# A change to a kernel

A Trainium2 kernel in raw Bass. Each change is traced through the code before it is run; then its result is given, and at the end why.

## The inputs

From the reference program:

~~~python
D_MODEL = 1024
BATCH = 1
SEQ = 512
DEPTH = 1
DEC_BATCH = 8
DEC_SEQ = 8
PAST_LEN = 1024
PAGE_SIZE = 128
N_ATT_HEADS = 16
ATT_HEAD_DIM = 64
N_KV_HEADS = 4
GQA = N_ATT_HEADS // N_KV_HEADS
ATT_WIDTH = N_ATT_HEADS * ATT_HEAD_DIM
KV_WIDTH = 2 * N_KV_HEADS * ATT_HEAD_DIM
BLK = 64
N_SEL = 16
WINDOW = 512
N_BRANCH = 3
Q_BLOCK = 128
N_BUCKETS = 32
MAX_DISTANCE = 128
SSD_HEADS = 16
SSD_HEAD_DIM = 64
SSD_INNER = SSD_HEADS * SSD_HEAD_DIM
SSD_GROUPS = 2
SSD_STATE = 128
CONV_W = 4
CONV_DIM = SSD_INNER + 2 * SSD_GROUPS * SSD_STATE
CHUNK = 128
D_MIX = ATT_WIDTH + SSD_INNER
D_FF = 2816
IN_SPLITS = (ATT_WIDTH, KV_WIDTH, KV_WIDTH, KV_WIDTH, N_BRANCH * N_ATT_HEADS, SSD_INNER, CONV_DIM, SSD_HEADS)
D_IN = ATT_WIDTH + 3 * KV_WIDTH + N_BRANCH * N_ATT_HEADS + SSD_INNER + CONV_DIM + SSD_HEADS
EPS = 1e-6
kernel_name = 'hymba_nsa_ssd_macaron_step'
~~~

The reference program's inputs, by name, type and shape:

~~~text
x_prompt: float32 [1, 512, 1024]
x_sample: float32 [8, 8, 1024]
cache_cmp_kv: float32 [1, 80, 128, 4, 2, 64]
cache_slc_kv: float32 [1, 80, 128, 4, 2, 64]
cache_win_kv: float32 [1, 8, 512, 4, 2, 64]
state_ssm: float32 [1, 8, 16, 64, 128]
state_conv: float32 [1, 8, 3, 1536]
page_table: int32 [8, 8]
rel_table: float32 [32, 16]
ffn1_pre: float32 [1, 1024]
ffn1_post: float32 [1, 1024]
ffn1_w_in: float32 [1, 1024, 5632]
ffn1_w_out: float32 [1, 2816, 1024]
mix_pre: float32 [1, 1024]
mix_post: float32 [1, 1024]
w_in: float32 [1, 1024, 5184]
w_out: float32 [1, 2048, 1024]
att_out_norm: float32 [1, 1024]
cmp_pe: float32 [1, 64, 2, 64]
w_cmp: float32 [1, 64, 2, 64, 64]
conv_w: float32 [1, 4, 1536]
conv_b: float32 [1, 1536]
dt_bias: float32 [1, 16]
a_log: float32 [1, 16]
d_skip: float32 [1, 16]
ssd_norm: float32 [1, 1024]
ffn2_pre: float32 [1, 1024]
ffn2_post: float32 [1, 1024]
ffn2_w_in: float32 [1, 1024, 5632]
ffn2_w_out: float32 [1, 2816, 1024]
~~~

## The kernel

This version passes the check below. Parts that the changes do not touch are left out, as marked.

~~~python
from contextlib import ExitStack
import numpy as np
import concourse.bass as bass
from concourse import mybir
F32 = mybir.dt.float32
I32 = mybir.dt.int32
F32R = mybir.dt.float32r
ALU = mybir.AluOpType
ACT = mybir.ActivationFunctionType
AXX = mybir.AxisListType.X
D_MODEL, SEQ, DEC_BATCH, DEC_SEQ, PAST_LEN, PAGE = 1024, 512, 8, 8, 1024, 128
N_HEADS, HD, N_KV, GQA = 16, 64, 4, 4
ATT_WIDTH, KV_WIDTH = 1024, 512
BLK, WINDOW, N_BUCKETS, MAX_DISTANCE = 64, 512, 32, 128
# ... lines 15 to 20 left out
P = 128
NS = DEC_BATCH * DEC_SEQ
T = SEQ + NS
TILES = [(i * P, P) for i in range(SEQ // P)] + [(SEQ, NS)]
# ... lines 25 to 27 left out
PAGES = PAST_LEN // PAGE
ALL_PAGES = DEC_BATCH * PAGES
# ... lines 30 to 32 left out
XP = XP_S + DEC_BATCH * XP_RUN
# ... lines 34 to 54 left out
def constants():
# ... lines 56 to 66 left out
    block = (2 * (order % PAGES) + order // PAGES).astype(np.float32)
# ... lines 68 to 71 left out
    rows[:NS, 2, :DEC_BATCH] = np.arange(NS)[:, None] // DEC_SEQ == np.arange(DEC_BATCH)[None, :]
    return {"c_hot": hot, "c_squares": squares, "c_rows": rows}
IDENT, TRI, ONES, BTRI, BONES, GROUP = range(6)
def turns(eng, first, count):
    yield 0
    with eng.Fori(1, count if first else count - 1) as i:
        yield i
    if not first:
        yield count - 1
def known(i):
    return isinstance(i, int)
# ... lines 83 to 97 left out
def build(nc, io, out):
    with ExitStack() as ctx:
# ... lines 100 to 120 left out
        kc_all = sb("kc_all", [P, 2, 2, ALL_PAGES])
# ... lines 122 to 127 left out
        arena = sb("arena", [P, AW])
# ... lines 129 to 131 left out
        PS = ctx.enter_context(nc.psum_tensor("PS", [P, 8, 512], F32))
        def at(o, *dims):
            n = int(np.prod(dims))
            assert o + n <= AW, (o, n)
            v = arena[:, o:o + n]
            if len(dims) == 1:
                return v
            names = "abcd"[:len(dims)]
            return v.rearrange("p (" + " ".join(names) + ") -> p " + " ".join(names),
                               **{c: d for c, d in zip(names[1:], dims[1:])})
        ident = sq6[:, IDENT, :]
        scr_r = nc.dram_tensor("scr_r", (N_HEADS, LEN_R), F32)
        scr_o = nc.dram_tensor("scr_o", (N_BRANCH, NS, ATT_WIDTH), F32)
# ... lines 145 to 150 left out
        def setup():
# ... lines 152 to 165 left out
            def load_pages(eng, first, count):
                with eng.Fori(0, count) as j:
                    page = eng.value_load(page_sb[0:1, bass.ds(j + first, 1)], min_val=0, max_val=N_POOL - 1)
                    eng.dma_start(pg[:, bass.ds((j + first) * 512, 512)],
                                  cache[bass.ds(page, 1), :, :].rearrange("a p n -> (a p) n")).then_inc(ld_p, 16)
# ... lines 171 to 179 left out
            with nc.Block() as block:
                @block.sync
                def _(sp):
# ... lines 183 to 190 left out
                    sp.dma_start(xnat[0:NS, 4, :], io["x_sample"].rearrange("b t d -> (b t) d")).then_inc(ld, 16)
# ... lines 192 to 196 left out
                    for half in range(2):
                        for odd in range(2):
                            sp.dma_start(kc_all[64 * odd:64 * odd + 64, :, half, :],
# ... lines 200 to 207 left out
                def _(act):
                    with nc.allow_non_contiguous_dma(reason="rows of 256 bytes; small vectors spread over partitions"):
# ... lines 210 to 222 left out
                        for k, name in enumerate(["dt_bias", "a_log"]):
                            h = io[name]
                            act.dma_start(small[:, k, :], bass.AP(h.tensor, 0, [[0, P], [1, SSD_HEADS]])).then_inc(s_small, 16)
                        for half in range(2):
                            act.dma_start(small[half * 64:half * 64 + 64, 3, 0:8],
                                          bass.AP(io["d_skip"].tensor, half, [[0, 64], [2, 8]])).then_inc(s_small, 16)
# ... lines 229 to 249 left out
                def _(pe):
# ... lines 251 to 282 left out
                    for q in range(4):
                        pe.wait_ge(ld_w[q % 2], 32 * (q // 2 + 1))
                        for j in range(QD):
                            c, d = (QD * q + j) // 64, (QD * q + j) % 64
                            rhs = bass.AP(pg.tensor, pg.offset + c * 64 + d, [pg.ap[0], [P, NCOL]])
# ... lines 288 to 347 left out
        class Norm:
            def __init__(self, tag, src):
                self.src = src
                self.sq, self.acc, self.tot, self.root, self.r = (sem(tag + n) for n in ("_sq", "_acc", "_tot", "_root", "_rstd"))
            def square(self, act, k):
                if k >= 3:
                    act.wait_ge(self.acc, k - 2)
                act.activation(sqr[:, k % 2, :] if k else sacc[:, :], self.src[:, k, :], ACT.Square,
# ... lines 356 to 373 left out
        def project_out(tag, w, kc, x, y, o_round, o_raw, gain, source=None, beside=None):
# ... lines 375 to 381 left out
            with nc.Block() as block:
                @block.sync
                def _(sp):
                    for m in turns(sp, True, KD):
                        for s in range(2):
                            if not known(m):
                                sp.wait_ge(s_l[s], m)
                            sp.dma_start(raw[s], wv[:, s * kp:(s + 1) * kp, bass.ds(m * P, P)]).then_inc(land[s], 16)
# ... lines 390 to 392 left out
                def _(pe):
                    for i in turns(pe, True, KD // 2):
                        for c in range(2):
                            m = 2 * i + c
                            for s in range(2):
                                pe.wait_ge(s_l[s], m + 1)
                                if s == 0 and not (known(m) and m < 2):
                                    pe.wait_ge(ev, m - 1)
                                for k in range(kp):
                                    if source is not None and known(m) and m == 0:
# ... lines 403 to 407 left out
                def _(act):
                    def round_piece(s, m):
                        act.wait_ge(land[s], (m + 1) * 16)
                        if not (known(m) and m == 0):
                            act.wait_ge(mm[s], m)
                        act.copy(ws[s].h, raw[s]).then_inc(s_h[s], 1)
                    for s in range(2):
                        round_piece(s, 0)
                    if source is not None:
                        for k in range(kc):
                            act.copy(x.h[:, k, :], source[:, k, :]).then_inc(s_src_h, 1)
# ... lines 419 to 454 left out
        def copies(sp, m):
            sp.dma_start(scr_t.ap()[bass.ds(2 * m, 2), :, :], scr_r.ap()[bass.ds(2 * m, 2), FIRST_T:FIRST_T + LEN_T].unsqueeze(1)
                         .to_broadcast([2, P, LEN_T])).then_inc(s_tables, 16)
            sp.dma_start(out["s_win_kv"][0, bass.ds(m, 1), 0:WINDOW - DEC_SEQ].rearrange("b t h c d -> b t (h c d)"),
                         io["cache_win_kv"][0, bass.ds(m, 1), DEC_SEQ:WINDOW].rearrange("b t h c d -> b t (h c d)")).then_inc(s_out, 16)
        def ffn(tag, w_in, w_out, pre, post, beside=None):
# ... lines 461 to 473 left out
            with nc.Block() as block:
                @block.sync
                def _(sp):
                    for c in turns(sp, True, KF):
                        for side in range(2):
                            if not known(c):
                                sp.wait_ge(s_l[side], c)
                            sp.dma_start(raw[side], wv[:, :, bass.ds(c * P + side * D_FF, P)]).then_inc(land[side], 16)
                @block.tensor
                def _(pe):
                    nrm.total(pe)
                    for i in turns(pe, True, KF // 2):
                        for j in range(2):
                            c = 2 * i + j
                            for side in range(2):
                                pe.wait_ge(s_l[side], c + 1)
                                if side == 0 and not (known(c) and c < 2):
                                    pe.wait_ge(s_prod, c - 1)
                                for k in range(KD):
                                    if known(c) and c == 0 and side == 0:
# ... lines 494 to 497 left out
                def _(act):
                    def round_piece(side, c):
                        act.wait_ge(land[side], (c + 1) * 16)
                        if not (known(c) and c == 0):
                            act.wait_ge(mm[side], c)
                        act.copy(ws[side].h, raw[side]).then_inc(s_h[side], 1)
# ... lines 504 to 508 left out
                    for k in range(KD):
                        act.wait_ge(s_x, k + 1)
                        act.copy(x.h[:, k, :], xt[k % 3]).then_inc(s_xh, 1)
                    for i in turns(act, False, KF // 2):
                        for j in range(2):
                            c = 2 * i + j
                            last = known(c) and c == KF - 1
# ... lines 516 to 522 left out
                            act.copy(h.h[:, bass.ds(c, 1), :].rearrange("p a n -> p (a n)"), tmp[j]).then_inc(s_hh, 1)
                @block.vector
                def _(dve):
# ... lines 526 to 544 left out
                    for i in turns(dve, False, KF // 2):
                        for j in range(2):
                            c = 2 * i + j
                            last = known(c) and c == KF - 1
# ... lines 549 to 552 left out
                            if not known(c) or c >= 2:
# ... lines 554 to 558 left out
                            row = bass.ds(c, 1)
# ... lines 560 to 564 left out
        O_OT = 0
        O_Q = O_OT + 16 * T
        O_NAT = O_Q + 8 * T
# ... lines 568 to 575 left out
        def mixer_in():
# ... lines 577 to 581 left out
            def load_q(sp, pair, g):
                for e in range(2):
                    sp.dma_start(raw[pair][:, :, 64 * e:64 * e + 64],
                                 w_in[:, :, bass.ds((8 * pair + 4 * e + g) * 64, 64)]).then_inc(land_q[pair], 16)
# ... lines 586 to 590 left out
            with nc.Block() as block:
                @block.sync
                def _(sp):
# ... lines 594 to 604 left out
                    for br in range(3):
# ... lines 606 to 608 left out
                        if br < 2:
                            sdst = [out["s_cmp_kv"], out["s_slc_kv"]][br]
                            sp.dma_start(sdst.rearrange("a b t h c d -> (a b t) (h c d)"), nat[0:NS, br, 4, :]).then_inc(s_out, 16)
                        else:
                            for b in range(DEC_BATCH):
                                sp.dma_start(out["s_win_kv"][0, b, WINDOW - DEC_SEQ:WINDOW].rearrange("t h c d -> t (h c d)"),
                                               nat[b * 8:b * 8 + 8, 2, 4, :]).then_inc(s_out, 16)
                    outs[0] += 3 + 2 + 8 + DEC_BATCH
# ... lines 617 to 638 left out
                def _(act):
# ... lines 640 to 642 left out
                    for k in range(KD):
                        act.wait_ge(s_xn, k + 1)
                        act.copy(xh.h[:, k, :], xn[:, k, :]).then_inc(s_h, 1)
                    u = 0
                    for br in range(3):
                        for i, (t0, n) in enumerate(TILES):
                            act.wait_ge(mm, u + 1)
                            act.copy(nat[0:n, br, i, :], PS[0:n, u % 4, :]).then_inc(ev, 1)
                            u += 1
                @block.vector
                def _(dve):
# ... lines 654 to 664 left out
                    dve.tensor_copy(gdt[0:NS, 4, :], PS[0:NS, 6, 256:320]).then_inc(s_ev2, 1)
# ... lines 666 to 671 left out
            with nc.Block() as block:
                @block.sync
                def _(sp):
                    with nc.allow_non_contiguous_dma(reason="rows of 256 bytes"):
                        with sp.Fori(1, GQA) as g:
# ... lines 677 to 679 left out
                    with sp.Fori(0, NC) as i:
                        for s in range(2):
                            sp.wait_ge(s_l[s], i + GQA)
                            sp.dma_start(raw[s], w_in[:, :, bass.ds(COL_Z + (2 * i + s) * P, P)]).then_inc(land[s], 16)
                @block.tensor
                def _(pe):
                    def chunk(s, n):
                        pe.wait_ge(s_l[s], n + 1)
                        if not (known(n) and n == 0):
# ... lines 689 to 692 left out
                    for g in turns(pe, True, GQA):
# ... lines 694 to 699 left out
                    with pe.Fori(0, NC) as i:
# ... lines 701 to 703 left out
                def _(act):
                    act.dma_start(stn, io["state_conv"].rearrange("a b w n -> (a b w) n")).then_inc(s_in, 16)
                    def round_piece(s, n, land_sem, value):
                        act.wait_ge(land_sem, value)
                        if not (known(n) and n == 0):
                            act.wait_ge(mm[s], n)
                        act.copy(ws[s].h, raw[s]).then_inc(s_h[s], 1)
                    for g in turns(act, True, GQA):
                        for s in range(2):
                            round_piece(s, g, land_q[s], (g + 1) * 32)
                    with act.Fori(0, NC) as i:
# ... lines 715 to 717 left out
                def _(dve):
# ... lines 719 to 724 left out
                    with dve.Fori(0, GQA) as g:
                        for s in range(2):
                            rest_of_piece(s, g + 1)
                            dve.wait_ge(mm[s], g + 1)
                            row = qT[:, bass.ds(4 * s + g, 1), :].rearrange("p a n -> p (a n)")
# ... lines 730 to 735 left out
                    with dve.Fori(0, 4) as i:
                        for s in range(2):
                            rest_of_piece(s, i + (GQA + 1))
                            dve.wait_ge(mm[s], i + (GQA + 1))
                            row = zT[:, bass.ds(2 * i + s, 1), :].rearrange("p a n -> p (a n)")
                            dve.tensor_copy(cut(row), both(2 * s)).then_inc(ev[s], 1)
                    def xbc(i, s):
                        dve.wait_ge(mm[s], i + (GQA + 5))
                        row = xp[:, bass.ds(2 * i + s, 1), :].rearrange("p a n -> p (a n)")
# ... lines 745 to 749 left out
                    with dve.Fori(0, 5) as i:
# ... lines 751 to 755 left out
        def finish_out():
            ynat = at(0, 5, D_MODEL)
            mm, ev = sem("fo_mm"), sem("fo_ev")
            with nc.Block() as block:
# ... lines 760 to 779 left out
                def _(sp):
                    for i in range(5):
# ... lines 782 to 784 left out
                        else:
                            sp.dma_start(out["y_sample"].rearrange("b t d -> (b t) d"), ynat[0:NS, 4, :]).then_inc(s_out, 16)
# ... lines 787 to 847 left out
        def ssd():
# ... lines 849 to 873 left out
            with nc.Block() as block:
                @block.sync
                def _(sp):
                    for b in range(DEC_BATCH):
# ... lines 878 to 883 left out
                    sp.wait_ge(S["hn"], DEC_BATCH)
                    sp.dma_start(s_states[DEC_BATCH - 1], h0[(DEC_BATCH - 1) % 3]).then_inc(s_ho[(DEC_BATCH - 1) % 3], 16)
                    for s in range(3):
                        sp.wait_ge(s_ho[s], 16 * ((DEC_BATCH + 2 - s) // 3))
# ... lines 888 to 892 left out
                def _(pe):
# ... lines 894 to 960 left out
                    n = NS
                    pe.wait_ge(S["cbm"], NC)
                    for b in range(DEC_BATCH):
# ... lines 964 to 989 left out
                def _(act):
# ... lines 991 to 1004 left out
                    for b in range(DEC_BATCH):
# ... lines 1006 to 1008 left out
                        for g in range(2):
                            act.copy(h0t[:, 4 * g:4 * g + 4, :].rearrange("p a b -> p (a b)"), PS[:, 4 + g, :]).then_inc(S["h0c"], 1)
                @block.vector
                def _(dve):
# ... lines 1013 to 1033 left out
                    for c, (t0, n) in enumerate(TILES):
# ... lines 1035 to 1074 left out
                        if sample:
                            for b in range(DEC_BATCH):
# ... lines 1077 to 1088 left out
                            dve.wait_ge(S["yoff"], NC - 1 + DEC_BATCH)
# ... lines 1090 to 1115 left out
                    dve.wait_ge(s_ho[0], 16 * ((DEC_BATCH + 2) // 3))
                    for g in range(2):
                        dve.tensor_copy(h0[0][:, 4 * g:4 * g + 4, :].rearrange("p a b -> p (a b)"), PS[:, 4 + g, :]).then_inc(S["psc"], 1)
        def ssd_gate_norm():
            s_g, s_sq, s_use, s_root, s_r, s_f = (sem("sn_" + n) for n in ("g", "sq", "use", "root", "r", "f"))
            gs = [at(O_XP, T), at(O_XP + T, T)]
            with nc.Block() as block:
# ... lines 1123 to 1134 left out
                def _(act):
# ... lines 1136 to 1141 left out
                    for g in range(2):
                        act.wait_ge(s_use, 4 * g + 4)
                        act.activation(gs[g][:, 0:SEQ], PS[:, 2 * g, :], ACT.Sqrt, bias=eps_sb[:, 0:1]).then_inc(s_root, 1)
                        act.activation(gs[g][:, SEQ:T], PS[:, 2 * g + 1, 0:NS], ACT.Sqrt, bias=eps_sb[:, 0:1]).then_inc(s_root, 1)
                @block.tensor
                def _(pe):
                    for k in range(8):
# ... lines 1149 to 1151 left out
                        pe.matmul(PS[:, 2 * g + 1, 0:NS], sq6[:, ONES, :], sqr[:, k % 2, SEQ:T], start=(k % 4 == 0),
                                  stop=(k % 4 == 3)).then_inc(s_use, 1)
        O_ON = O_Z
        O_SG = O_ON + 5 * ATT_WIDTH
        O_KTN = O_SG + 5 * 48
        O_FREE = O_KTN + 256
        onat, sg, ktn = at(O_ON, 5, ATT_WIDTH), at(O_SG, 5, 48), at(O_KTN, 2, 2, NS)
        def kt_transposes(pe, bank, rows, row0=0):
            for h in range(N_KV):
                c0 = h * P - (HD if h % 2 else 0)
                m = pe.transpose(PS[:, bank, h * P:h * P + rows.shape[0]], rows[:, c0:c0 + P], ident[0:rows.shape[0], 0:rows.shape[0]])
            return m
        def kt_halves(bank, n):
            v = PS[:, bank, :].rearrange("p (a e n) -> p a e n", a=2, e=2)
            return v[0:64, :, 0, 0:n], v[64:P, :, 1, 0:n]
        def compress_prompt():
# ... lines 1168 to 1179 left out
            names = ("mm", "ck", "kc", "t", "vt", "z", "vb", "kt", "ktc", "s", "x", "e", "p", "pt", "ptc", "o", "oc", "dch", "sg")
            S = {n: sem("pc_" + n) for n in names}
            w = io["w_cmp"].rearrange("a l c d e -> (a l) (c d) e")
            with nc.Block() as block:
# ... lines 1184 to 1207 left out
                def _(pe):
                    u = 0
                    for br in range(2):
                        for i, (t0, n) in enumerate(TILES):
                            if u >= 2:
                                pe.wait_ge(S["ktc"], 2 * (u - 1))
                            kt_transposes(pe, 4 + u % 2, nat[0:n, 1 + br, i, :]).then_inc(S["kt"], 1)
                            u += 1
                    for q in range(4):
                        pe.wait_ge(wl[q % 2], 32 * (q // 2 + 1))
                        for j in range(32):
                            c, d = (32 * q + j) // 64, (32 * q + j) % 64
                            for half in range(2):
                                base = nat[64 * half:64 * half + 64, 0, 0:4, :]
                                rhs = bass.AP(base.tensor, base.offset + c * 64 + d, [base.ap[0], [P, 16]])
# ... lines 1223 to 1248 left out
                def _(act):
                    act.activation(sg[:, :, :], gdt[:, :, 0:48], ACT.Sigmoid).then_inc(S["sg"], 1)
                    u = 0
                    for br in range(2):
                        for i, (t0, n) in enumerate(TILES):
                            act.wait_ge(S["kt"], u + 1)
                            lo, hi = kt_halves(4 + u % 2, n)
                            dst = ktp[:, br, :, t0:t0 + n] if i < 4 else ktn[:, br, :, :]
                            act.copy(dst[0:64], lo).then_inc(S["ktc"], 1)
                            act.copy(dst[64:P], hi).then_inc(S["ktc"], 1)
                            u += 1
                    for i in range(4):
# ... lines 1261 to 1265 left out
                        act.copy(pT, PS[:, 2, 0:P]).then_inc(S["ptc"], 1)
                        act.wait_ge(S["o"], i + 1)
                        for g in range(2):
                            act.copy(onat[:, i, 512 * g:512 * g + 512], PS[:, g, :]).then_inc(S["oc"], 1)
# ... lines 1270 to 1295 left out
        def attend_prompt():
# ... lines 1297 to 1312 left out
            with nc.Block() as block:
                @block.sync
                def _(sp):
                    sp.wait_ge(s_tables, 16 * KD)
                    for g in range(GQA):
                        for kv in range(N_KV):
                            if g:
                                sp.wait_ge(S["x"], NU * (g - 1) + 8 * (kv + 1))
                            sp.dma_start(mh[:, kv, :], bass.AP(scr_t, (4 * kv + g) * P * LEN_T + P - 1, [[LEN_T - 1, P], [1, SEQ]])
                                         ).then_inc(s_mh[kv], 16)
                @block.tensor
                def _(pe):
                    with pe.Fori(0, GQA) as g:
# ... lines 1326 to 1359 left out
                def _(act):
                    with act.Fori(0, GQA) as g:
                        base = g * NU
                        def to_sbuf(u):
                            n = (units[u][2] + 1) * P
                            act.wait_ge(S["t"], base + u + 1)
                            if u >= 3:
                                act.wait_ge(S["o"], base + u - 2)
                            act.copy(PT[u % 3][:, 0:n], PS[:, BT + u % 3, 0:n]).then_inc(S["pt"], 1)
                        for u in range(NU):
                            n = (units[u][2] + 1) * P
                            act.wait_ge(S["nm"], base + u + 1)
                            act.activation(Sx[u % 4][:, 0:n], Sx[u % 4][:, 0:n], ACT.Exp, bias=st[:, u % 8, 1:2],
                                           accum_out=st[:, u % 8, 2:3]).then_inc(S["e"], 1)
                            if u:
                                to_sbuf(u - 1)
                        to_sbuf(NU - 1)
                @block.vector
                def _(dve):
                    dve.memset(spare, 0.0).then_inc(S["b"], 1)
                    with dve.Fori(0, GQA) as g:
                        base = g * NU
                        dve.wait_ge(S["b"], base + 1)
                        for pair in range(2):
                            ins = dve.tensor_copy(qg[:, pair, :], qT[:, bass.ds(4 * pair + g, 1), 0:SEQ].rearrange("p a n -> p (a n)"))
                        ins.then_inc(S["qg"], 1)
                        def invert(u):
                            dve.wait_ge(S["e"], base + u + 1)
                            dve.reciprocal(st[:, u % 8, 3:4], st[:, u % 8, 2:3]).then_inc(S["d1"], 1)
                        def finish(u):
                            kv, br, i = units[u]
                            dve.wait_ge(S["d1"], base + u + 1)
                            dve.tensor_tensor(st[:, u % 8, 3:4], st[:, u % 8, 3:4],
                                              sg[:, i, bass.ds((4 * kv + g) * 3 + 1 + br, 1)], ALU.mult).then_inc(S["d2"], 1)
                            dve.wait_ge(S["d2"], base + u + 1)
                            dve.wait_ge(S["o"], base + u + 1)
                            dst = onat[:, i, bass.ds((4 * kv + g) * HD, HD)]
                            dve.scalar_tensor_tensor(dst, PS[:, BO + u % 2, 0:HD], st[:, u % 8, 3:4], dst, ALU.mult, ALU.add
                                                     ).then_inc(S["b"], 1)
                        for u in range(NU):
                            kv, br, i = units[u]
                            n = (i + 1) * P
                            dve.wait_ge(s_mh[kv], (g + 1) * 16)
                            dve.wait_ge(S["s"], base + u + 1)
                            if u >= LAG:
                                invert(u - LAG)
                            else:
                                dve.memset(spare, 0.0)
                            dve.tensor_tensor_reduce(Sx[u % 4][:, 0:n], PS[:, u % 3, 0:n], mh[:, kv, SEQ - n:SEQ], 1.0, 3.0 * MASKED,
                                                     ALU.add, ALU.max, st[:, u % 8, 0:1]).then_inc(S["x"], 1)
                            if u >= LAG:
                                finish(u - LAG)
                            dve.wait_ge(S["x"], base + u + 1)
                            dve.tensor_scalar(st[:, u % 8, 1:2], st[:, u % 8, 0:1], -1.0, None, ALU.mult).then_inc(S["nm"], 1)
                        for u in range(NU - LAG, NU):
                            invert(u)
                            finish(u)
        def attend_sample():
            o = O_FREE
            qbd = at(o, DEC_BATCH, 2, P)
            kt = at(o + 2048, 2, PAST_LEN)
            ktw = at(o + 4096, 2, WINDOW)
            Ss = at(o + 5120, PAST_LEN + NS)
            Sw = at(o + 6208, WINDOW + NS)
            bs = at(o + 6784, PAST_LEN)
            bw = at(o + 7808, WINDOW)
            bn = at(o + 8320, 120)
            cb = at(o + 8440, 2, 120)
            pc = at(o + 8680, 2, ALL_PAGES)
            pcT = at(o + 8808, 2, P)
# ... lines 1430 to 1436 stand in the diff
            pgs = [at(O_OT, PAGES, 512), at(O_NAT, PAGES, 512)]
            pgw = [pgw0, at(O_NAT + 2 * 5 * 512, 4, 512)]
            names = ("bias", "z", "fill", "qbd", "cbz", "qb", "cs", "nmc", "ec", "pn", "pct", "pctc", "kt", "ktc", "ss", "sw",
                     "nms", "nmw", "es", "ew", "tp", "tpc", "ov", "osc", "og", "dch")
            S = {n: sem("sa_" + n) for n in names}
            lp = [sem(f"sa_pg{s}") for s in range(2)]
            lw = [sem(f"sa_pw{s}") for s in range(2)]
            cache = io["cache_slc_kv"].rearrange("a n p h c d -> (a n) p (h c d)")
            win = io["cache_win_kv"].rearrange("a b (i p) h c d -> (a b) p i (h c d)", p=P)
            with nc.Block() as block:
                @block.sync
                def _(sp):
                    with nc.allow_non_contiguous_dma(reason="strided biases of the compressed blocks"):
                        sp.dma_start(bs, bass.AP(scr_r, TOP_R - PAST_LEN, [[LEN_R, N_HEADS], [-1, DEC_SEQ], [1, PAST_LEN]])).then_inc(S["bias"], 16)
                        sp.dma_start(bw, bass.AP(scr_w, TOP_W - WINDOW, [[LEN_W, N_HEADS], [-1, DEC_SEQ], [1, WINDOW]])).then_inc(S["bias"], 16)
                        sp.wait_ge(S["fill"], 2)
                        sp.dma_start(bn[:, 56:64], bass.AP(scr_r, TOP_R, [[LEN_R, N_HEADS], [-1, DEC_SEQ], [1, DEC_SEQ]])).then_inc(S["bias"], 16)
                    def load(s, b):
                        for j in range(PAGES):
                            page = sp.value_load(page_sb[0:1, bass.ds(b * PAGES + j, 1)], min_val=0, max_val=N_POOL - 1)
                            sp.dma_start(pgs[s][:, j, :], cache[bass.ds(page, 1), :, :].rearrange("a p n -> (a p) n")).then_inc(lp[s], 16)
                        sp.dma_start(pgw[s], win[bass.ds(b, 1), :, :, :].rearrange("a p i n -> (a p) i n")).then_inc(lw[s], 16)
                    for s in range(2):
                        load(s, s)
                    with sp.Fori(0, DEC_BATCH // 2 - 1) as i:
                        for s in range(2):
                            sp.wait_ge(S["ov"], i * 2 + (s + 1))
                            load(s, i * 2 + (s + 2))
                @block.gpsimd
                def _(pool):
                    pool.memset(qbd[:, :, :, :], 0.0).then_inc(S["z"], 1)
                    for b in range(DEC_BATCH):
                        pool.wait_ge(S["osc"], b + 1)
                        for br in range(3):
                            pool.dma_start(bass.AP(scr_o, (br * NS + b * DEC_SEQ) * ATT_WIDTH,
                                                   [[HD, N_HEADS], [ATT_WIDTH, DEC_SEQ], [1, HD]]), osb[:, br, :]).then_inc(S["og"], 16)
                    pool.wait_ge(S["og"], 16 * 3 * DEC_BATCH)
# ... lines 1474 to 1514 stand in the diff
                            for half in range(2):
                                m = pe.transpose(PS[0:64, 1, P + half * P:2 * P + half * P], pc[:, half, :], ident)
                            m.then_inc(S["pct"], 1)
# ... lines 1518 to 1523 stand in the diff
                                m = pe.transpose(PS[:, 2, j * P:(j + 1) * P], Sw[:, j * P:(j + 1) * P], ident)
                            m.then_inc(S["tp"], 1)
                            pe.transpose(PS[0:64, 3, 0:P], Sw[:, 512:576], ident)
                            pe.transpose(PS[0:64, 3, P:2 * P], Ss[:, 1024:1088], ident).then_inc(S["tp"], 1)
                            for half in range(2):
                                pe.wait_ge(S["tpc"], i * 8 + (4 * s + half + 1))
                                for j in range(4):
                                    c0 = 512 * half + j * P
                                    m = pe.transpose(PS[:, 2 + half, j * P:(j + 1) * P], Ss[:, c0:c0 + P], ident)
                                m.then_inc(S["tp"], 1)
                            vcols = lambda rows: rows.rearrange("p (h c d) -> p h c d", h=N_KV, c=2)[:, :, 1, :]
                            for j in range(5):
                                v = vcols(pgw[s][:, j, :]) if j < 4 else vcols(nat[0:NS, 2, 4, :])
                                pr = PTw[:, j, :] if j < 4 else PTw[0:NS, 4, :]
                                pe.matmul(PS[:, 6, 0:256], pr, v, start=(j == 0), stop=(j == 4))
                            pe.wait_ge(S["tpc"], i * 8 + (4 * s + 4))
                            for j in range(9):
                                v = vcols(pgs[s][:, j, :]) if j < 8 else vcols(nat[0:NS, 1, 4, :])
                                pr = PTs[:, j, :] if j < 8 else PTs[0:NS, 8, :]
                                m = pe.matmul(PS[:, 7, 256:512], pr, v, start=(j == 0), stop=(j == 8))
                            m.then_inc(S["ov"], 1)
# ... lines 1545 to 1565 stand in the diff
                            act.copy(PTw[0:NS, 4, :], PS[0:NS, 3, 0:P])
                            act.copy(PTs[0:NS, 8, :], PS[0:NS, 3, P:2 * P]).then_inc(S["tpc"], 1)
                            for half in range(2):
                                act.wait_ge(S["tp"], i * 8 + (4 * s + 3 + half))
                                act.copy(PTs[:, 4 * half:4 * half + 4, :].rearrange("p a n -> p (a n)"), PS[:, 2 + half, :]).then_inc(S["tpc"], 1)
                @block.vector
                def _(dve):
                    ch = Chain(dve, S["dch"])
                    dve.memset(bn, MASKED).then_inc(S["fill"], 1)
                    dve.memset(cb[:, :, :], MASKED).then_inc(S["fill"], 1)
                    dve.wait_ge(S["z"], 1)
                    for p in range(2):
                        for e in range(2):
                            src = qT[64 * e:64 * e + 64, 4 * p:4 * p + 4, SEQ:T].rearrange("p g (b t) -> p g b t", t=DEC_SEQ)
                            c0 = (2 * p + e) * 32
                            dst = qbd[64 * e:64 * e + 64, :, p, c0:c0 + 32].rearrange("p b (g t) -> p g b t", t=DEC_SEQ)
                            for g in range(GQA):
                                ins = dve.tensor_copy(dst[:, g], src[:, g])
                    ins.then_inc(S["qbd"], 1)
                    dve.wait_ge(S["qbd"], 1)
                    dve.wait_ge(S["bias"], 16 * 3)
                    ends = bs.rearrange("p (g a l) -> p a g l", a=2, l=BLK)[:, :, :, BLK - 1]
# ... lines 1588 to 1599 stand in the diff
                            ch.link(dve.tensor_reduce(st[:, 0:1], pc[:, :, :].rearrange("p a n -> p (a n)"), AXX, ALU.max))
                            dve.tensor_scalar(st[:, 1:2], st[:, 0:1], 0.1 * MASKED, -1.0, ALU.max, ALU.mult).then_inc(S["nmc"], 1)
                            dve.wait_ge(S["ec"], b2 + (s + 1))
                            ch.link(dve.tensor_scalar(st[:, 2:3], st[:, 2:3], 1e-30, None, ALU.max))
                            ch.link(dve.reciprocal(st[:, 3:4], st[:, 2:3]))
                            dve.tensor_scalar(pc[:, :, :], pc[:, :, :], st[:, 3:4], None, ALU.mult).then_inc(S["pn"], 1)
                            dve.wait_ge(S["sw"], b2 + (s + 1))
                            ch.link(dve.tensor_tensor(Sw[:, 0:512], PS[:, 6, :], bw, ALU.add))
                            ch.link(dve.tensor_tensor(Sw[:, 512:576], PS[:, 0, P + NS:P + 2 * NS], bn[:, bass.ds(off, 64)], ALU.add))
                            ch.link(dve.tensor_reduce(st[:, 4:5], Sw, AXX, ALU.max))
                            dve.tensor_scalar(st[:, 5:6], st[:, 4:5], -1.0, None, ALU.mult).then_inc(S["nmw"], 1)
                            dve.wait_ge(S["pct"], b2 + (s + 1))
                            dve.tensor_copy(pcT[0:64, :, :], PS[0:64, 1, P:3 * P].rearrange("p (a n) -> p a n", a=2)).then_inc(S["pctc"], 1)
                            ch.link(dve.tensor_tensor(sel[:, 0, :], PS[:, 1, 0:16], crow[:, 1, :], ALU.add))
                            ch.link(dve.tensor_reduce(st[:, 12:13], sel[:, 0, :], AXX, ALU.min))
                            ch.link(dve.scalar_tensor_tensor(sel[:, 1, :], sel[:, 0, :], st[:, 12:13], crow[:, 0, :], ALU.is_equal, ALU.mult))
                            ch.link(dve.tensor_reduce(st[:, 13:14], sel[:, 1, :], AXX, ALU.max))
                            ch.link(dve.tensor_scalar(sel[:, 2, :], crow[:, 0, :], st[:, 13:14], MASKED, ALU.is_equal, ALU.mult))
                            dve.wait_ge(S["ss"], b2 + (s + 1))
                            for half in range(2):
                                ch.link(dve.tensor_tensor(Ss[:, 512 * half:512 * half + 512], PS[:, 4 + half, :],
                                                          bs[:, 512 * half:512 * half + 512], ALU.add))
                            ch.link(dve.tensor_tensor(Ss[:, 1024:1088], PS[:, 0, P:P + NS], bn[:, bass.ds(off, 64)], ALU.add))
                            for half in range(2):
                                v = Ss[:, 0:1024].rearrange("p (g a l) -> p g a l", a=2, l=BLK)[:, :, half, :]
# ... lines 1625 to 1635 stand in the diff
                                r = slice(32 * h, 32 * h + 32)
                                dve.tensor_copy(osb[r, 0, :], PS[r, 7, HD * h:HD * h + HD])
                                dve.tensor_scalar(osb[r, 1, :], PS[r, 7, 256 + HD * h:256 + HD * h + HD], st[r, 11:12], None, ALU.mult)
                                ins = dve.tensor_scalar(osb[r, 2, :], PS[r, 6, HD * h:HD * h + HD], st[r, 7:8], None, ALU.mult)
                            ins.then_inc(S["osc"], 1)
                    ch.leave(DEC_BATCH // 2)
        def attention_out():
            og = at(O_Q, 3, N_HEADS, HD)
            junk = at(O_FREE, ATT_WIDTH)
            st = at(O_FREE + 1024, 5, 2)
            S = {n: sem("ao_" + n) for n in ("dch", "sq", "rt", "n", "t", "c", "z", "ld")}
            with nc.Block() as block:
                @block.sync
                def _(sp):
                    sp.dma_start(og[0:NS, :, :, :].rearrange("p r h d -> p r (h d)"),
                                 scr_o.ap().rearrange("r t n -> t r n")).then_inc(S["ld"], 16)
                @block.vector
                def _(dve):
                    ch = Chain(dve, S["dch"])
                    dve.wait_ge(S["ld"], 16)
                    g3 = sg[0:NS, 4, :].rearrange("p (h r) -> p h r", r=3)
                    for br in range(3):
                        ch.link(dve.tensor_tensor(og[0:NS, br, :, :], og[0:NS, br, :, :],
                                                  g3[:, :, br:br + 1].to_broadcast([NS, 16, HD]), ALU.mult))
                    flat = [og[0:NS, br, :, :].rearrange("p h d -> p (h d)") for br in range(3)]
                    ch.link(dve.tensor_tensor(flat[0], flat[0], flat[1], ALU.add))
                    dve.tensor_tensor(onat[0:NS, 4, :], flat[0], flat[2], ALU.add).then_inc(S["z"], 1)
                    for i, (t0, n) in enumerate(TILES):
                        dve.wait_ge(S["rt"], i + 1)
                        ch.link(dve.reciprocal(st[0:n, i, 1:2], st[0:n, i, 1:2]))
                        dve.tensor_scalar(onat[0:n, i, :], onat[0:n, i, :], st[0:n, i, 1:2], None, ALU.mult).then_inc(S["n"], 1)
                    u = 0
                    for i, (t0, n) in enumerate(TILES):
                        for q in range(2):
                            dve.wait_ge(S["t"], u + 1)
                            for j in range(4):
                                k = 4 * q + j
                                ins = dve.tensor_scalar(oT[:, k, t0:t0 + n], PS[:, u % 4, j * P:j * P + n],
                                                        gT[:, 8 * GATT + k:8 * GATT + k + 1], None, ALU.mult)
                            ins.then_inc(S["c"], 1)
                            u += 1
                @block.scalar
                def _(act):
                    for i, (t0, n) in enumerate(TILES):
                        if i == 4:
                            act.wait_ge(S["z"], 1)
                        act.activation(junk[0:n, :], onat[0:n, i, :], ACT.Square, scale=ATT_WIDTH ** -0.5,
                                       accum_out=st[0:n, i, 0:1]).then_inc(S["sq"], 1)
                        act.wait_ge(S["sq"], i + 1)
                        act.activation(st[0:n, i, 1:2], st[0:n, i, 0:1], ACT.Sqrt, bias=eps_sb[0:n, 0:1]).then_inc(S["rt"], 1)
                @block.tensor
                def _(pe):
                    u = 0
                    for i, (t0, n) in enumerate(TILES):
                        pe.wait_ge(S["n"], i + 1)
                        for q in range(2):
                            if u >= 4:
                                pe.wait_ge(S["c"], u - 3)
                            for j in range(4):
                                m = pe.transpose(PS[:, u % 4, j * P:j * P + n], onat[0:n, i, (4 * q + j) * P:(4 * q + j + 1) * P], ident[0:n, 0:n])
                            m.then_inc(S["t"], 1)
                            u += 1
        def mixer_out():
            x = Split("mo_x", O_Q, D_MIX // P, T)
            o = O_Q + 2 * (D_MIX // P) * T
            kp = D_MIX // P // 2
            project_out("mo", io["w_out"].rearrange("a k n -> (a k) n"), D_MIX // P, x, at(o, KD, T), o + KD * T,
# ... lines 1703 to 1744 left out
~~~

## The check

Each version is built for the chip and then run in the instruction-level simulator with its race detector on. The run must end, and the outputs must be finite and agree with the reference within bounds. A version can fail by a data race, a semaphore race, a deadlock, NaN or inf, wrong values, a read of memory that it has not written, or a refusal by the build. The simulator fills memory that was never written with NaN and refuses most reads of bytes that still belong to an earlier tile.

## Change 1, to the kernel above

~~~diff
--- before.py
+++ after.py
@@ -1430,7 +1430,7 @@
             PTs = at(o + 9064, 9, P)
             PTw = at(o + 10216, 5, P)
             osb = at(o + 10856, 3, HD)
-            qb = at(o + 11048, 2, P)
+            qb = [at(o + 11048, 2, P), at(o + 13440, 2, P)]
             pgw0 = at(o + 11304, 4, 512)
             st = at(o + 13352, 24)
             sel = at(o + 13376, 4, 16)
@@ -1474,41 +1474,43 @@
                 @block.tensor
                 def _(pe):
                     pe.wait_ge(S["z"], 1)
-                    for i in turns(pe, True, DEC_BATCH // 2):
+                    def keys(s, i):
+                        first = known(i) and i == 0
+                        for j in range(12):
+                            if j == 0:
+                                pe.wait_ge(lp[s], (i + 1) * (16 * PAGES))
+                            if j == 8:
+                                pe.wait_ge(lw[s], (i + 1) * 16)
+                            if j >= 2:
+                                pe.wait_ge(S["ktc"], i * 48 + (24 * s + 2 * (j - 1)))
+                            elif j == 0 and not first:
+                                pe.wait_ge(S["tpc"], i * 8 + (4 * s - 4))
+                            src = pgs[s][:, j, :] if j < 8 else pgw[s][:, j - 8, :]
+                            kt_transposes(pe, 2 + j % 2, src).then_inc(S["kt"], 1)
+                    keys(0, 0)
+                    for i in turns(pe, False, DEC_BATCH // 2):
                         for s in range(2):
                             b2 = i * 2
                             pe.wait_ge(S["qb"], b2 + (s + 1))
                             for p in range(2):
-                                m = pe.matmul(PS[:, 0, 0:P], qb[:, p, :], kc_all[:, p, :, :].rearrange("p a b -> p (a b)"),
+                                m = pe.matmul(PS[:, 0, 0:P], qb[s][:, p, :], kc_all[:, p, :, :].rearrange("p a b -> p (a b)"),
                                               start=(p == 0), stop=(p == 1))
                             m.then_inc(S["cs"], 1)
-                            for j in range(12):
-                                if j == 0:
-                                    pe.wait_ge(lp[s], (i + 1) * (16 * PAGES))
-                                if j == 8:
-                                    pe.wait_ge(lw[s], (i + 1) * 16)
-                                if j < 2:
-                                    if j == 0 and not (known(i) and s == 0):
-                                        pe.wait_ge(S["tpc"], i * 8 + 4 * s)
-                                else:
-                                    pe.wait_ge(S["ktc"], b2 * 24 + (24 * s + 2 * (j - 1)))
-                                src = pgs[s][:, j, :] if j < 8 else pgw[s][:, j - 8, :]
-                                kt_transposes(pe, 2 + j % 2, src).then_inc(S["kt"], 1)
                             pe.wait_ge(S["ktc"], b2 * 24 + (24 * s + 16))
                             for half in range(2):
                                 for p in range(2):
-                                    pe.matmul(PS[:, 4 + half, :], qb[:, p, :], kt[:, p, 512 * half:512 * half + 512], start=(p == 0), stop=(p == 1))
+                                    pe.matmul(PS[:, 4 + half, :], qb[s][:, p, :], kt[:, p, 512 * half:512 * half + 512], start=(p == 0), stop=(p == 1))
                             pe.wait_ge(S["nmc"], b2 + (s + 1))
                             for p in range(2):
-                                m = pe.matmul(PS[:, 0, P:P + NS], qb[:, p, :], ktn[:, 0, p, :], start=(p == 0), stop=(p == 1))
+                                m = pe.matmul(PS[:, 0, P:P + NS], qb[s][:, p, :], ktn[:, 0, p, :], start=(p == 0), stop=(p == 1))
                             m.then_inc(S["ss"], 1)
                             pe.wait_ge(S["ktc"], b2 * 24 + (24 * s + 24))
-                            if not (known(i) and s == 0):
+                            if not (known(i) and i == 0 and s == 0):
                                 pe.wait_ge(S["osc"], b2 + s)
                             for p in range(2):
-                                pe.matmul(PS[:, 6, :], qb[:, p, :], ktw[:, p, :], start=(p == 0), stop=(p == 1))
+                                pe.matmul(PS[:, 6, :], qb[s][:, p, :], ktw[:, p, :], start=(p == 0), stop=(p == 1))
                             for p in range(2):
-                                m = pe.matmul(PS[:, 0, P + NS:P + 2 * NS], qb[:, p, :], ktn[:, 1, p, :], start=(p == 0), stop=(p == 1))
+                                m = pe.matmul(PS[:, 0, P + NS:P + 2 * NS], qb[s][:, p, :], ktn[:, 1, p, :], start=(p == 0), stop=(p == 1))
                             m.then_inc(S["sw"], 1)
                             pe.wait_ge(S["pn"], b2 + (s + 1))
                             pe.matmul(PS[:, 1, 0:16], sq6[:, GROUP, :], pc[:, :, bass.ds(b2 * 8 + 8 * s, 8)], start=True, stop=True)
@@ -1518,6 +1520,11 @@
                             pe.wait_ge(S["pctc"], b2 + (s + 1))
                             for half in range(2):
                                 m = pe.matmul(PS[:, 7, 0:256], pcT[0:64, half, :], vc_all[:, half, :], start=(half == 0), stop=(half == 1))
+                            if s == 0:
+                                keys(1, i)
+                            elif not (known(i) and i):
+                                keys(0, i + 1)
+                            pe.wait_ge(S["ktc"], b2 * 24 + (24 * s + (24 if known(i) and i and s else 48)))
                             pe.wait_ge(S["ew"], b2 + (s + 1))
                             pe.wait_ge(S["es"], b2 + (s + 1))
                             for j in range(4):
@@ -1545,21 +1552,29 @@
                 @block.scalar
                 def _(act):
                     act.wait_ge(S["z"], 1)
-                    with act.Fori(0, DEC_BATCH // 2) as i:
+                    def keys(which, tiles):
+                        i, s = which
+                        for j in tiles:
+                            act.wait_ge(S["kt"], i * 24 + (12 * s + j + 1))
+                            lo, hi = kt_halves(2 + j % 2, P)
+                            dst = kt[:, :, j * P:(j + 1) * P] if j < 8 else ktw[:, :, (j - 8) * P:(j - 7) * P]
+                            act.copy(dst[0:64], lo).then_inc(S["ktc"], 1)
+                            act.copy(dst[64:P], hi).then_inc(S["ktc"], 1)
+                    keys((0, 0), range(12))
+                    for i in turns(act, False, DEC_BATCH // 2):
                         for s in range(2):
                             b2 = i * 2
                             act.wait_ge(S["nmc"], b2 + (s + 1))
                             act.activation(pc[:, :, :], pc[:, :, :], ACT.Exp, bias=st[:, 1:2], accum_out=st[:, 2:3]).then_inc(S["ec"], 1)
-                            for j in range(12):
-                                act.wait_ge(S["kt"], i * 24 + (12 * s + j + 1))
-                                lo, hi = kt_halves(2 + j % 2, P)
-                                dst = kt[:, :, j * P:(j + 1) * P] if j < 8 else ktw[:, :, (j - 8) * P:(j - 7) * P]
-                                act.copy(dst[0:64], lo).then_inc(S["ktc"], 1)
-                                act.copy(dst[64:P], hi).then_inc(S["ktc"], 1)
                             act.wait_ge(S["nmw"], b2 + (s + 1))
                             act.activation(Sw, Sw, ACT.Exp, bias=st[:, 5:6], accum_out=st[:, 6:7]).then_inc(S["ew"], 1)
+                            more = s == 0 or not (known(i) and i)
+                            if more:
+                                keys((i, 1) if s == 0 else (i + 1, 0), range(8))
                             act.wait_ge(S["nms"], b2 + (s + 1))
                             act.activation(Ss, Ss, ACT.Exp, bias=st[:, 9:10], accum_out=st[:, 10:11]).then_inc(S["es"], 1)
+                            if more:
+                                keys((i, 1) if s == 0 else (i + 1, 0), range(8, 12))
                             act.wait_ge(S["tp"], i * 8 + (4 * s + 1))
                             act.copy(PTw[:, 0:4, :].rearrange("p a n -> p (a n)"), PS[:, 2, :]).then_inc(S["tpc"], 1)
                             act.wait_ge(S["tp"], i * 8 + (4 * s + 2))
@@ -1588,12 +1603,14 @@
                     dve.tensor_copy(cb[:, :, 56:64], ends).then_inc(S["cbz"], 1)
                     dve.wait_ge(S["cbz"], 1)
                     PER = 40
-                    for i in turns(dve, True, DEC_BATCH // 2):
+                    def query(s, b):
+                        dve.tensor_copy(qb[s], qbd[:, bass.ds(b, 1), :, :].rearrange("p a b n -> p (a b) n")).then_inc(S["qb"], 1)
+                    query(0, 0)
+                    for i in turns(dve, False, DEC_BATCH // 2):
                         ch.enter(i, PER)
                         for s in range(2):
                             b2 = i * 2
                             off = 56 - (b2 * 8 + 8 * s)
-                            dve.tensor_copy(qb[:, :, :], qbd[:, bass.ds(b2 + s, 1), :, :].rearrange("p a b n -> p (a b) n")).then_inc(S["qb"], 1)
                             dve.wait_ge(S["cs"], b2 + (s + 1))
                             ch.link(dve.tensor_tensor(pc[:, :, :], PS[:, 0, 0:P].rearrange("p (a n) -> p a n", a=2),
                                                       cb[:, :, bass.ds(off, 64)], ALU.add))
@@ -1625,11 +1642,13 @@
                                 ch.link(dve.tensor_tensor(v, v, sel[:, 2, 8 * half:8 * half + 8].unsqueeze(2).to_broadcast([P, 8, BLK]), ALU.add))
                             ch.link(dve.tensor_reduce(st[:, 8:9], Ss, AXX, ALU.max))
                             dve.tensor_scalar(st[:, 9:10], st[:, 8:9], -1.0, None, ALU.mult).then_inc(S["nms"], 1)
+                            if s == 0 or not (known(i) and i):
+                                query(1 - s, b2 + (s + 1))
                             dve.wait_ge(S["es"], b2 + (s + 1))
                             dve.wait_ge(S["ew"], b2 + (s + 1))
                             ch.link(dve.reciprocal(st[:, 7:8], st[:, 6:7]))
                             ch.link(dve.reciprocal(st[:, 11:12], st[:, 10:11]))
-                            if not (known(i) and s == 0):
+                            if not (known(i) and i == 0 and s == 0):
                                 dve.wait_ge(S["og"], i * (2 * 48) + 48 * s)
                             dve.wait_ge(S["ov"], b2 + (s + 1))
                             for h in range(N_KV):
~~~

### Trace

1. Hunks in order.
- Hunk 1: `qb` becomes two [P,2,128] views, the second at `o + 13440`.
- Hunk 2 (PE): the 12 key-tile transposes (banks 2 and 3; semaphores `lp`, `lw`, `ktc`, `tpc`, `kt`) move into `keys(s, i)`. One call precedes the loop, which becomes `turns(pe, False, 4)`. Matmuls read `qb[s]`, and the `osc` guard gains `i == 0`.
- Hunk 3 (PE): `keys` for the next sequence follows the bank 7 matmul, then a `ktc` wait.
- Hunk 4 (ACT): the key copies into `kt`/`ktw` move one sequence ahead, split 8 + 4 around the `Ss` Exp.
- Hunk 5 (DVE): `query` fills `qb[s]`, once before the loop.
- Hunk 6 (DVE): the next `query` follows `nms`; the `og` guard gains `i == 0`.

2. Space. `sel` is 4*16 = 64 words at 13376 and ends at 13440, where the new `qb` starts; it ends at 13696. The old top was 13440, so growth is 256 words (1 KiB per partition). `pgs` lies at `O_OT` and `O_NAT`, below `O_FREE`. `AW` and part of the layout are left out, and `at` asserts the limit. No printed overlap appears.

3. Trip counts. `turns(.., False, 4)` yields 0, a register 1..2, then 3. `known(i) and i` is truthy only at 3. PE key calls: (0,0); then at i=0 `keys(1,0)` and `keys(0,1)`; at i=1 (1,1),(0,2); at i=2 (1,2),(0,3); at i=3 only (1,3). That is 8 calls. ACT's `more` gives the same sequence: (i,1) at s=0, (i+1,0) at s=1, none at (3,1). `kt` totals 96 and `ktc` 192 on both sides.

4. Is a page tile present at each key call? `keys(0, i+1)` runs in (i,1) and waits `lp[0] >= (i+2)*128` and `lw[0] >= (i+2)*16`. Sync issues that load after `ov >= 2i+1`, which PE raised at the end of (i,0). `keys(1, i)` needs the load gated by `ov >= 2i`, raised by (i-1,1). No cycle. The load overwrites a slot only after `ov` of its previous owner, whose key transposes came earlier on PE.

5. Can a key transpose strike bank 2 or 3 while ACT still reads it?
- Tiles j >= 2 wait for `ktc >= 48i + 24s + 2(j-1)`, which covers tile j-2.
- For j=0 of `keys(1,i)` the wait is `tpc >= 8i`, all four counts of every sequence through (i-1,1); with i=0 there is nothing earlier except `keys(0,0)`.
- For `keys(0,i+1)` it is `8(i+1)-4 = 8i+4`, everything through (i,0).
- Tiles 10 and 11 of the preceding key set are covered by `pe.wait_ge(S["ktc"], b2 * 24 + (24 * s + 24))`, earlier in the same trip.
The skipped wait at known i=0 is harmless for both s.

6. Do the softmax transposes then overwrite key tiles? The new wait is `48i + 24s + 48` while a next set exists: (0,0) gives 48, (0,1) gives 72, (2,1) gives 168, (3,0) gives 192. At (3,1) it is 144+24+24 = 192. Each equals the full copy count of the set just issued, so both banks are drained before `PS[:, 2, ...]` is rewritten.

7. `kt` and `ktw` remain single-buffered. Can ACT overwrite them under the current score matmuls? ACT copies tile j only after the `kt` count of the next set, raised by PE transposes issued after all `kt` and `ktw` matmuls of the current sequence. The Trainium skill's TensorE page states that matmuls start and complete in program order, so that count proves the reads done. The reads in turn wait for counts +16 and +24 of their own set.

8. Deadlock? At (0,0) PE passes `qb`, issues `cs`, needs `ktc` 16 and 24 from ACT's preloop copies, and needs `nmc` from DVE after `cs`. DVE waits for `ec`, which ACT gives after those copies, then `sw`, then gives `nmw`. PE needs `pn` and `pctc`, both before anything new. PE then enters keys; ACT reaches its first eight after `ew`, then needs `nms` for `Ss`. DVE reaches `nms` using `sw`, `pct`, `ss`, all issued before PE's keys. ACT then copies the last four and PE goes on. ACT waiting on `kt` blocks no DVE step leading to PE's keys. Middle trips repeat this.

9. `qb` reuse. `query(1-s, b2+s+1)` writes the other buffer after DVE has passed `sw` of the current sequence. Every read of that buffer belongs to an earlier sequence, ahead of that `sw` on PE. The count goes 1 before the loop, then 2 at (0,0), up to 8; PE waits for `b2+s+1`. Index `b2+s+1` tops out at 7. `qbd` was waited for before `query(0,0)`, and the shapes [P,2,128] agree.

10. The early `qb` lets PE start the next sequence while DVE still evacuates the current one. Its first write is bank 0 (`cs`). DVE's bank 0 reads precede `nms`, ACT's `es` follows `nms`, and PE waited for `es` before its softmax transposes. The same chain protects banks 4 and 5. The next bank 0 writes wait for `nmc`. Banks 6 and 7, which DVE may still be reading, are guarded by `osc >= b2+s`. That guard is kept at i=3 because the exemption now demands i == 0; at (3,0) it needs 6. Bank 1 waits for `pn`, later than the DVE evacuation. The PSUM page's same-bank collision finds no unordered pair here.

11. In-place buffers. DVE writes the next `pc`, `Sw` and `Ss` after the next `cs`, `sw`, `ss`, all later on PE than the transposes of the old contents. `PTs`/`PTw` are rewritten after the next `tp`, later than the old `ov`. The `og` guard at (3,0) is 288 = 6*48, correct.

12. Chain accounting. Links per s: 1+1+2+3+5+2+1+2+1+2 = 20, so 40 per trip equals `PER`, and `query` adds none. `ch.enter` now receives a plain 3 on the last trip; the body of `Chain` is left out. A base of 3*40 = 120 would suit it, but this stays unseen.

13. Forecast. No printed line leaves a read or bank reuse unordered. The riskiest new access is ACT filling `kt` for the next sequence, closed by the `kt` wait on later PE transposes; the early bank 0 write is closed by `es`. The residue is the unseen `AW` and `Chain`. The version is expected to pass.

Verdict before the run: it passes the check (chance of passing: 87 in 100).

### Result

The version passed the check.

## Why change 1 passed

A near version failed with a data race:

~~~text
RaceCondition: Single-core race (core 0)
WRITE(arena) without proper synchronization with prior op READ(arena) that updates sa_og to 256, but this WRITE only waited on sa_og >= 240 since its last clear or decrement (128 increments before that are not counted). The prior op is SDMA packets on SWDGE queue 0 (qPoolDynamic) engines 0,1,2,3,4,5,6,7,8,9,10,11,12,13,14,15 (#15 on engine 0).
[cut]
~~~

From that version to this one:

~~~diff
--- before.py
+++ after.py
@@ -1506,5 +1506,5 @@
                             m.then_inc(S["ss"], 1)
                             pe.wait_ge(S["ktc"], b2 * 24 + (24 * s + 24))
-                            if not (known(i) and s == 0):
+                            if not (known(i) and i == 0 and s == 0):
                                 pe.wait_ge(S["osc"], b2 + s)
                             for p in range(2):
@@ -1649,5 +1649,5 @@
                             ch.link(dve.reciprocal(st[:, 7:8], st[:, 6:7]))
                             ch.link(dve.reciprocal(st[:, 11:12], st[:, 10:11]))
-                            if not (known(i) and s == 0):
+                            if not (known(i) and i == 0 and s == 0):
                                 dve.wait_ge(S["og"], i * (2 * 48) + 48 * s)
                             dve.wait_ge(S["ov"], b2 + (s + 1))
~~~

The weakest place was the peeled last trip. The old PE and DVE loops ran as `turns(..., True, ...)`, whose only known index is 0, so `known(i) and s == 0` exempted just the first sequence. This change uses `turns(..., False, ...)`, which yields known 0, a register running 1 to 2, then known 3. The old guard would therefore also drop the waits at (3,0).

The near version shows it on DVE. Its last `og` wait was at (2,1): 2*96 + 48 = 240, as the message says. The pool engine sends three DMAs of 16 per sequence, so five sequences give 240 and the first DMA of the sixth, reading `osb[:, 0, :]`, brings 256. At (3,0) DVE rewrites `osb` without waiting for it; the pair is likely that DMA and `dve.tensor_copy(osb[r, 0, :], ...)`. `ov` says nothing about the DMA.

Adding `i == 0` restores `og >= 288` there. The same edit restores PE's `osc >= 6` before bank 6 is overwritten; a version lacking only that wait is not run. The rule, that a reused buffer needs proper synchronization with its last reader, comes from the message. The early key copies hold because `kt` is raised by transposes behind the score matmuls, and the Trainium skill's TensorE page has matmuls complete in program order.

On a chip. No chip run of this version is shown, and a pass in the simulator leaves that open.

The trace in hindsight. The forecast was right. Steps 10 and 11 decided it: they saw that the exemption now demands `i == 0` and worked out 6 for `osc` and 288 = 6*48 for `og` at (3,0), the wait whose absence the near version's message reports. Steps 5 to 7 and 9 close other reuse risks, and step 8 rules out a deadlock. Steps 2 and 12 left `AW` and the body of `Chain` open, since those lines are left out; the pass settles that the build accepted the extra 256 words and that the check found no fault with a plain 3 passed to `ch.enter`.

To carry over. When a change peels a last iteration so that its index becomes a known integer, re-evaluate every guard that uses "index is known" to mean "first trip", and compute the wait it would skip on that peeled trip.
